# A change to a kernel

A Trainium2 kernel in Tile for eight cores. Each change is traced through the code before it is run; then its result is given, and at the end why.

## The inputs

From the reference program:

~~~python
D_MODEL = 1024
BATCH = 1
SEQ = 1024
DEPTH = 1
DILATED_PATTERNS = ((128, 1), (512, 4), (2048, 16))
N_GROUPS = len(DILATED_PATTERNS)
HEADS_PER_GROUP = 4
N_HEADS_A = N_GROUPS * HEADS_PER_GROUP
HEAD_DIM = 128
QKV_WIDTH = N_HEADS_A * HEAD_DIM
ATTN_OUT = HEADS_PER_GROUP * HEAD_DIM
CONV_DIM = D_MODEL
CONV_WIDTH = 31
D_FF = 2816
FFN_CONV_WIDTH = 3
N_BUCKETS = 32
MAX_DISTANCE = 2048
IN_WIDTH = 3 * QKV_WIDTH + 2 * CONV_DIM + 2 * D_MODEL
RMS_EPS = 1e-6
LN_EPS = 1e-5
NEG_INF = -1e30
kernel_name = "hybrid_dilated_attn_conformer_convffn"
_drawn_inputs = setup_float32
def setup_float32(seed: int = 0) -> dict:
    key = jax.random.key(0)
    ks = jax.random.split(key, 24)
    f32 = jnp.float32
    nrm = lambda k, shape, scale: jax.random.normal(k, shape, f32) * scale
    gain = lambda k, shape: 1.0 + 0.05 * jax.random.normal(k, shape, f32)
    return {
        "x": jax.random.normal(ks[0], (BATCH, SEQ, D_MODEL), f32),
        "w_in": nrm(ks[1], (DEPTH, D_MODEL, IN_WIDTH), D_MODEL ** -0.5),
        "b_gate": nrm(ks[2], (DEPTH, 2 * D_MODEL), 0.02),
        "rel_bias": nrm(ks[3], (N_BUCKETS, N_HEADS_A), 0.5),
        "w_attn_out": nrm(ks[4], (DEPTH, ATTN_OUT, D_MODEL), ATTN_OUT ** -0.5),
        "conv_dw_w": nrm(ks[5], (DEPTH, CONV_WIDTH, CONV_DIM), CONV_WIDTH ** -0.5),
        "conv_dw_b": nrm(ks[6], (DEPTH, CONV_DIM), 0.02),
        "conv_ln_g": gain(ks[7], (DEPTH, CONV_DIM)),
        "conv_ln_b": nrm(ks[8], (DEPTH, CONV_DIM), 0.02),
        "conv_pw_w": nrm(ks[9], (DEPTH, CONV_DIM, D_MODEL), CONV_DIM ** -0.5),
        "w_out": nrm(ks[10], (DEPTH, D_MODEL, D_MODEL), D_MODEL ** -0.5),
        "norm_mix_pre": gain(ks[11], (DEPTH, D_MODEL)),
        "norm_mix_post": gain(ks[12], (DEPTH, D_MODEL)),
        "norm_ffn_pre": gain(ks[13], (DEPTH, D_MODEL)),
        "norm_ffn_post": gain(ks[14], (DEPTH, D_MODEL)),
        "w_up": nrm(ks[15], (DEPTH, D_MODEL, 2 * D_FF), D_MODEL ** -0.5),
        "ffn_conv_w": nrm(ks[16], (DEPTH, FFN_CONV_WIDTH, 2 * D_FF), FFN_CONV_WIDTH ** -0.5),
        "ffn_conv_b": nrm(ks[17], (DEPTH, 2 * D_FF), 0.02),
        "w_down": nrm(ks[18], (DEPTH, D_FF, D_MODEL), D_FF ** -0.5),
    }
def setup_float32(seed=0):
    import zlib
    import numpy as np
    out = dict(_drawn_inputs(seed))
    spreads = {}
    factors = {'b_gate': 8.0, 'conv_ln_b': 3.492, 'ffn_conv_b': 3.476}
    for name, (base, spread) in spreads.items():
        noise = np.random.default_rng([zlib.crc32(name.encode()), seed]).standard_normal(out[name].shape)
        drawn = base * np.exp(spread * noise) if base else spread * noise
        out[name] = __import__('jax').numpy.asarray(drawn.astype(out[name].dtype))
    for name, factor in factors.items():
        out[name] = (out[name] * factor).astype(out[name].dtype)
    return out
def setup_inputs():
    return {k: jnp.asarray(v).astype(jnp.bfloat16) for k, v in setup_float32(0).items()}
~~~

## The kernel

This version passes the check below.

~~~python
from contextlib import ExitStack
import math
import numpy as np
import ml_dtypes
import concourse.bass as bass
import concourse.tile as tile
import concourse.replica_groups as rgs
from concourse import mybir
BF = mybir.dt.bfloat16
F32 = mybir.dt.float32
ACT = mybir.ActivationFunctionType
ALU = mybir.AluOpType
AX = mybir.AxisListType
GROUPS = [list(range(8))]
P = 128
K8 = 8
TK = 130
ARMS = 512
NPE = 13
NDV = 13
NPO = 5
TAGS = {
    "wglu": "xs_b", "crecv": "an", "ohs": "w_ao", "bc": "w_pw0", "tg": "sendC", "xo_h": "cs", "xo_tok": "t1", "g_post": "cs",
    "x1": "recv_c", "mixed": "hoT", "x1t": "sq", "fin": "tz", "h2": "zc", "h2n": "hoT", "nmu2": "rv", "var": "rv",
    "wd0": "w_g0", "wd1": "w_g1", "wd2": "w_g2", "wd3": "w_g3", "wd4": "w_pw0", "wd5": "w_pw1",
    "fu": "th", "accP": "th", "every0": "w_ao", "every1": "w_o0", "ft": "accD", "dg": "pT1", "R": "pe1", "hN": "xs_a", "jk0": "pe0", "jk1": "pe1",
    "wu0": "wu0", "wu1": "hT", "wu2": "xs_b", "wu3": "wk", "wu4": "wv", "wu5": "xs_a", "wu6": "wq", "wu7": "diag",
    "wu8": "wu0", "wu9": "hT", "wu10": "xs_b",
    "ac0": "qT", "ac1": "kT", "ac2": "kv0", "ad0": "vt", "ad1": "pT0", "ad2": "pT1", "ge0": "B", "ge1": "cn", "ge2": "sendC",
}
BUFS = {"sq": 2, "rv": 2}
XN = ("pe0", "pe1", "pT0", "pT1")
XW = 640
def input_shard_spec():
    return {}
def _bucket(d):
    me = 16
    df = np.maximum(d, 1).astype(np.float32)
    large = me + (np.log(df / np.float32(me)) / np.float32(math.log(2048 / me)) * np.float32(16)).astype(np.int32)
    large = np.minimum(large, 31)
    return np.where(d < me, d, large)
def _onehot():
    tab = np.zeros((33, 5 * XW), np.float32)
    for t in range(5):
        for y in range(XW):
            dl = 511 - y
            if t == 0:
                d, r = 2 * dl, 1
            elif t == 1:
                d, r = 2 * dl - 1, 1
            elif t == 2:
                d, r = 2 * dl + 1, 1
            elif t == 3:
                d, r = 2 * dl, 4
            else:
                d, r = 2 * dl, 16
            ok = d >= 0 and d % r == 0 and d // r <= 128
            tab[int(_bucket(np.array([d]))[0]) if ok else 32, t * XW + y] = 1.0
    return tab.astype(ml_dtypes.bfloat16)
def kernel(tc, ins, outs):
    nc = tc.nc
    V, S, T, G, Q = nc.vector, nc.scalar, nc.tensor, nc.gpsimd, nc.sync
    st = ExitStack()
    pid = nc.partition_id()
    par = pid % 2
    oth = (pid + 1) % 2
    slot = pid // 2
    x = ins["x"]
    w_in = ins["w_in"][0]
    out = outs[0][0]
    ident_c = nc.inline_tensor(np.eye(128).astype(ml_dtypes.bfloat16), name="ident_c")
    rev_c = nc.inline_tensor(np.eye(128)[::-1].astype(ml_dtypes.bfloat16), name="rev_c")
    oh_c = nc.inline_tensor(_onehot(), name="oh_c")
    hm = np.ones((8, 128), np.float32)
    hm[0] = 0.0
    hm_c = nc.inline_tensor(hm, name="hm_c")
    dram = st.enter_context(tc.tile_pool(name="dr", bufs=1, space=bass.MemoryType.DRAM))
    sb = st.enter_context(tc.tile_pool(name="sb", bufs=1))
    def mk(shape, dt, name, tag=None, bufs=1):
        return sb.tile(list(shape), dt, name=name, tag=TAGS.get(name, tag or name), bufs=BUFS.get(TAGS[name], 1) if name in TAGS else bufs)
    hT = mk([P, K8, 512], BF, name="hT")
    wq3 = [mk([P, K8, 3, P], BF, name="w" + c) for c in "qkv"]
    diag = mk([P, NPE, P], BF, name="diag")
    cn = mk([P, 30 + 1024], BF, name="cn")
    B = mk([P, 1408], BF, name="B")
    ident = mk([P, P], BF, name="ident")
    rev = mk([P, P], BF, name="rev")
    vecA = mk([P, 8], F32, name="vecA")
    vecB = mk([P, 32], F32, name="vecB")
    ones = mk([P, P], BF, name="ones")
    vecT = mk([P, 232], F32, name="vecT")
    xoT = mk([P, K8, TK], BF, name="xoT")
    hoT = mk([P, K8, TK], BF, name="hoT")
    recv_c = mk([P, K8, TK], BF, name="recv_c")
    recv_a = mk([P, K8, 65], BF, name="recv_a")
    hmask = mk([P, 1], F32, name="hmask")
    V.memset(ones[:], 1.0 / 1024)
    I32 = mybir.dt.int32
    MAGIC = float(0x5F3759DF)
    HS = math.sqrt(0.375)
    def rsqrt(out, v, n, name):
        y = mk([P, n], F32, name="qy" + name, tag="qy" + str(n), bufs=2)
        a = mk([P, n], F32, name="qa" + name, tag="qa" + str(n), bufs=2)
        V.tensor_scalar(out=y[:].bitcast(I32), in0=v.bitcast(I32), scalar1=-0.5, scalar2=MAGIC, op0=ALU.mult, op1=ALU.add)
        V.scalar_tensor_tensor(out=a[:], in0=y[:], scalar=HS, in1=y[:], op0=ALU.mult, op1=ALU.mult)
        V.tensor_tensor(out=a[:], in0=a[:], in1=v, op=ALU.mult)
        V.scalar_tensor_tensor(out=a[:], in0=a[:], scalar=-HS * 10.0 / 3.0, in1=a[:], op0=ALU.add, op1=ALU.mult)
        V.scalar_tensor_tensor(out=out, in0=a[:], scalar=1.875, in1=y[:], op0=ALU.add, op1=ALU.mult)
    st.enter_context(tc.manual_schedule(engines={mybir.EngineType.PE, mybir.EngineType.Activation, mybir.EngineType.DVE, mybir.EngineType.SP}))
    def rows(ap):
        return ap.rearrange("(r c) -> r c", c=P)
    xr = x[0].rearrange("(l two) d -> two l d", two=2)
    xs = mk([P, 4, 1024], BF, name="xs_a")
    wglu = mk([P, K8, 2, 2 * P], BF, name="wglu")
    wv = w_in[:, 0:4608].rearrange("(k p) (s j c) -> j p k s c", p=P, s=9, j=4)
    wg = w_in[:, 4608:6656].rearrange("(k p) (s j c) -> j p k s c", p=P, s=2, j=4)
    vec0 = mk([8, P], BF, name="vec0")
    vec1 = mk([32, P], BF, name="vec1")
    vec2 = mk([128, P], BF, name="vec2")
    vec3 = mk([96, P], BF, name="vec3")
    rbj = mk([33, 3], BF, name="rbj")
    xo_tok = mk([P, 1024], BF, name="xo_tok")
    xo_h = mk([2, 1024], BF, name="xo_h")
    ohs = mk([33, 4 * XW], BF, name="ohs")
    bc = mk([1, 4 * XW], BF, name="bc")
    big = []
    def ld(out, in_, depth=3):
        d = Q.dma_start(out=out, in_=in_)
        if len(big) >= depth:
            tc.add_manual_dep(d.ins, big[-depth].ins.name, mybir.DependencyInfo(mybir.DependencyClass.Sync, mybir.DependencyReason.DATA), reason="bound the load backlog")
        big.append(d)
    S.dma_start(out=ident[:], in_=ident_c[:])
    S.dma_start(out=vec0[:], in_=rows(ins["norm_mix_pre"][0]))
    for n in range(4):
        ld(out=xs[:, n, :], in_=xr[bass.ds(par, 1), n * P:(n + 1) * P, :].rearrange("o l d -> (o l) d"))
    for h in range(4):
        for s in (1, 0):
            ld(out=wglu[:, 2 * h:2 * h + 2, s, :], in_=wg[bass.ds(slot, 1), :, 2 * h:2 * h + 2, s, :].rearrange("o p k c -> (o p) k c"), depth=5)
    glu_last = big[-1]
    for s in (6, 7, 8, 3, 0, 4, 1, 5, 2):
        ld(out=wq3[s // 3][:, :, s % 3, :], in_=wv[bass.ds(slot, 1), :, :, s, :].rearrange("o p k c -> (o p) k c"))
    V.memset(rbj[:], -1e30)
    G.dma_start(out=rbj[0:32, :], in_=ins["rel_bias"].rearrange("b (g j) -> j b g", j=4)[bass.ds(slot, 1), :, :].rearrange("o b g -> (o b) g"), allow_slow_non_contiguous=True)
    gl = G.dma_start(out=rev[:], in_=rev_c[:])
    tc.add_manual_dep(gl.ins, glu_last.ins.name, mybir.DependencyInfo(mybir.DependencyClass.Sync, mybir.DependencyReason.DATA), reason="the GLU weights go first")
    G.dma_start(out=ohs[:, 0:XW], in_=oh_c[:, 0:XW])
    G.dma_start(out=ohs[:, XW:2 * XW], in_=oh_c[:, :].rearrange("b (t y) -> t b y", t=5)[bass.ds(par + 1, 1), :, :].rearrange("o b y -> (o b) y"))
    G.dma_start(out=ohs[:, 2 * XW:4 * XW], in_=oh_c[:, 3 * XW:5 * XW])
    G.dma_start(out=vec1[1:32, :], in_=ins["conv_dw_w"][0].rearrange("t (j c) -> j t c", c=P)[bass.ds(pid, 1), :, :].rearrange("o t c -> (o t) c"))
    G.dma_start(out=vec1[0:1, :], in_=rows(ins["conv_dw_b"][0])[bass.ds(pid, 1), :])
    wz = mk([P, 512], BF, name="wz")
    V.memset(wz[:], 0.0)
    def warm(n, pw_):
        for _ in range(n):
            T.matmul(pw_[:], lhsT=wz[:, 0:P], rhs=wz[:], start=True, stop=True)
    ps_cm = tc.tile_pool(name="ps", bufs=1, space=bass.MemoryType.PSUM)
    ps = ps_cm.__enter__()
    def mm_ps(shape=(P, 512), dt=F32):
        return ps.tile(list(shape), dt, name="mm", tag="mm", bufs=3)
    def tr_ps(shape):
        return ps.tile(list(shape), BF, name="tr", tag="tr", bufs=1)
    tv = mm_ps([P, 8], BF)
    T.transpose(tv[:], vec0[:], ident[0:8, 0:8])
    V.tensor_copy(out=vecA[:], in_=tv[:])
    gpre = vecA[:, 0:8]
    lng = vecT[:, 0:8]
    lnb = vecT[:, 8:16]
    gpost = vecT[:, 16:24]
    bgate = vecT[:, 24:40]
    gffn = vecT[:, 40:48]
    fcw = vecT[:, 48:180]
    fcb = vecT[:, 180:224]
    dww = vecB[:, 1:32]
    dwb = mk([P, 1], F32, name="dwb")
    def vec1_cm():
        tv1 = mm_ps([P, 32], BF)
        T.transpose(tv1[:], vec1[:], ident[0:32, 0:32])
        V.tensor_scalar(out=vecB[:], in0=tv1[:], scalar1=0.5, scalar2=None, op0=ALU.mult)
        V.tensor_copy(out=dwb[:], in_=tv1[:, 0:1])
        for t0, t1_ in ((0, 6), (6, NPE)):
            G.tensor_tensor(out=diag[:, t0:t1_, :], in0=ident[:].unsqueeze(1).to_broadcast([P, t1_ - t0, P]),
                            in1=dww[:, t0:t1_].unsqueeze(2).to_broadcast([P, t1_ - t0, P]), op=ALU.mult)
    scr = dram.tile([1, 4 * XW], BF, name="scr")
    cuts = sorted(set(range(0, 4 * XW, 512)) | set(range(0, 4 * XW, XW)) | {4 * XW})
    bps = {}
    def bias_mm(h):
        bps[h] = ps.tile([P, 1536], F32, name="bps", tag="sp", bufs=1)
        for a, b in zip(cuts, cuts[1:]):
            if (a >= 1536) == (h == 1):
                g = (0, 0, 1, 2)[a // XW]
                T.matmul(bps[h][0:1, a - 1536 * h:b - 1536 * h], lhsT=rbj[:, g:g + 1], rhs=ohs[:, a:b], start=True, stop=True, skip_group_check=True)
    def bias_ev(h):
        a, b = ((0, 1536), (1536, 4 * XW))[h]
        S.copy(out=bc[0:1, a:b], in_=bps[h][0:1, 0:b - a])
    def bias_st():
        S.dma_start(out=scr[:], in_=bc[:])
    def bias_ld():
        for (c, t, tt) in ((0, 0, 1), (256, 1, 1), (512, 2, 2), (896, 3, 3)):
            n = 128 * (tt + 1)
            off = t * XW + 511 - 128 * tt - 127
            a0 = scr[0, off:off + n]
            Q.dma_start(out=B[:, c:c + n], in_=bass.AP(a0.tensor, a0.offset, [[1, P], [1, n]]))
    G.dma_start(out=xo_tok[:], in_=x[0][bass.ds(pid * 128, 128), :])
    G.dma_start(out=xo_h[:], in_=x[0][bass.ds(((pid + 7) % 8) * 128 + 126, 2), :])
    V.memset(vec2[:], 0.0)
    G.dma_start(out=vec2[0:8, :], in_=rows(ins["conv_ln_g"][0]))
    G.dma_start(out=vec2[8:16, :], in_=rows(ins["conv_ln_b"][0]))
    G.dma_start(out=vec2[16:24, :], in_=rows(ins["norm_mix_post"][0]))
    G.dma_start(out=vec2[24:40, :], in_=rows(ins["b_gate"][0]))
    G.dma_start(out=vec2[40:48, :], in_=rows(ins["norm_ffn_pre"][0]))
    fw = ins["ffn_conv_w"][0].flatten().rearrange("(r c) -> r c", c=P)
    G.dma_start(out=vec2[48:128, :], in_=fw[0:80, :])
    G.dma_start(out=vec3[0:52, :], in_=fw[80:132, :])
    G.dma_start(out=vec3[52:96, :], in_=rows(ins["ffn_conv_b"][0]))
    G.dma_start(out=hmask[:], in_=hm_c[:].rearrange("r (p o) -> r p o", o=1)[bass.ds(pid, 1), :, :].rearrange("r p o -> (r p) o"), allow_slow_non_contiguous=True)
    epsT = mk([P, 1], F32, name="epsT")
    V.memset(epsT[:], 1e-6)
    ssx = mk([P, 4], F32, name="ssx")
    rsx = mk([P, 4], F32, name="rsx")
    def sumsq(n, e):
        junk = mk([P, 1024], BF, name="junk", tag=XN[n % 4])
        if e is V:
            V.tensor_tensor_reduce(out=junk[:], in0=xs[:, n, :], in1=xs[:, n, :], op0=ALU.mult, op1=ALU.add, scale=1.0 / 1024, scalar=0.0, accum_out=ssx[:, n:n + 1])
        else:
            S.activation(out=junk[:], in_=xs[:, n, :], func=ACT.Square, scale=1.0 / 32, accum_out=ssx[:, n:n + 1])
    def rstd4():
        S.activation(out=rsx[:], in_=ssx[:], func=ACT.Abs_reciprocal_sqrt, bias=epsT[:])
    PG = {}
    c2 = mk([P, 2, 512], BF, name="c2")
    crecv = mk([P, 512], BF, name="crecv")
    kvr = mk([P, 2, 512], BF, name="kvr")
    cn2 = cn[:, 30:30 + 1024].rearrange("p (l two) -> p two l", two=2)
    tgs = {}
    def glu_ev1(b):
        pv, pg = PG[b]
        tg = tgs[b] = mk([P, 512], BF, name="tg", tag="tg", bufs=2)
        V.tensor_tensor(out=pg[:], in0=pg[:], in1=R[:], op=ALU.mult)
        S.activation(out=tg[:], in_=pg[:], func=ACT.Tanh, scale=0.5)
    def glu_ev2(b):
        pv, pg = PG[b]
        V.scalar_tensor_tensor(out=c2[:, b, :], in0=tgs[b][:], scalar=1.0, in1=pv[:], op0=ALU.add, op1=ALU.mult)
        V.tensor_tensor(out=c2[:, b, :], in0=c2[:, b, :], in1=R[:], op=ALU.mult)
    cc_cm = tc.collective(replica_groups=GROUPS, shared_outs=[crecv[:], kvr[:], recv_c[:], recv_a[:]], sems=4)
    cc = cc_cm.__enter__()
    def pair_send(i, dst, src_of):
        for arm in tc.SwitchCoreId([mybir.EngineType.Pool], n=ARMS):
            rank = arm.logical % 8
            phys = rgs.logical_to_physical_core_id(arm.logical - rank + (rank ^ 1), arm.node_id_4)
            mask = rgs.get_dma_mask_from_physical(arm.pa.phys, phys)
            assert bin(mask).count("1") == 16
            to = rgs.CoreAddress.from_physical(phys)
            cc.remote_dma(dst, src_of(rank % 2), remote_sem=cc.sems[i], pid=to.pnc, routing_id=to.rid, dma_engine_mask=mask)
        cc.wait_inc(cc.sems[i], 16, acquire=[dst])
    def a2a(i, dst, src):
        inc = cc.remote_dma_broadcast_einops(dst, src, remote_sem=cc.sems[i], rearrange="R p S f -> S p R f")
        cc.wait_inc(cc.sems[i], inc, acquire=[dst])
    qT = mk([P, 3, 512], BF, name="qT")
    kT = mk([P, 2, 512], BF, name="kT")
    kv0 = mk([P, 2, 512], BF, name="kv0")
    vt = mk([P, 2, 4, P], BF, name="vt")
    def kproj(g):
        pk = mm_ps()
        for k in range(8):
            T.matmul(pk[:], lhsT=wq3[1][:, k, g, :], rhs=hN[:, k, :], start=(k == 0), stop=(k == 7))
        S.copy(out=kv0[:, 0, :] if g == 0 else kT[:, g - 1, :], in_=pk[:])
    def qproj(g):
        pq = mm_ps()
        for k in range(8):
            T.matmul(pq[:], lhsT=wq3[0][:, k, g, :], rhs=hN[:, k, :], start=(k == 0), stop=(k == 7))
        S.mul(out=qT[:, g, :], in_=pq[:], mul=float(128 ** -0.5))
    def vproj(n):
        pvv = mm_ps()
        for k in range(8):
            T.matmul(pvv[:, 0:384], lhsT=hT[:, k, n * P:(n + 1) * P], rhs=wq3[2][:, k, :, :], start=(k == 0), stop=(k == 7))
        S.activation(out=kv0[:, 1, n * P:(n + 1) * P], in_=pvv[:, 0:128], func=ACT.Copy, scale=rsx[:, n:n + 1])
        S.activation(out=vt[:, :, n, :], in_=pvv[:, 128:384].rearrange("p (g c) -> p g c", g=2), func=ACT.Copy, scale=rsx[:, n:n + 1])
    V.memset(cn[:, 0:30], 0.0)
    pre = mk([P, 1], F32, name="pre")
    S.activation(out=pre[:], in_=epsT[:], func=ACT.Abs_reciprocal_sqrt)
    sumsq(0, S)
    sumsq(1, V)
    sumsq(2, S)
    tpa = ps.tile([P, 6, 512], BF, name="tpa", tag="sp", bufs=1)
    tpb = mm_ps([P, 2, 512], BF)
    tk = [tpb[:, k, :] for k in range(2)] + [tpa[:, k, :] for k in range(6)]
    for n in range(4):
        for k in range(8):
            T.transpose(tk[k][:, n * P:(n + 1) * P], xs[:, n, k * P:(k + 1) * P], ident[:])
    sumsq(3, S)
    rstd4()
    for k in (2, 5):
        S.activation(out=hT[:, k, :], in_=tk[k], func=ACT.Copy, scale=gpre[:, k:k + 1])
    def hev(k):
        V.tensor_scalar(out=hT[:, k, :], in0=tk[k], scalar1=gpre[:, k:k + 1], scalar2=None, op0=ALU.mult)
    for k in (0, 1, 3, 4):
        hev(k)
    dg = mk([P, 4, P], BF, name="dg")
    for n in range(4):
        V.tensor_scalar(out=dg[:, n, :], in0=ident[:], scalar1=rsx[:, n:n + 1], scalar2=1024.0, op0=ALU.mult, op1=ALU.mult)
    for k in (6, 7):
        hev(k)
    R = mk([P, 512], BF, name="R")
    pg0 = ps.tile([P, 512], F32, name="pg", tag="tr", bufs=1)
    pv0 = ps.tile([P, 512], F32, name="pv", tag="po", bufs=1)
    pg1 = mm_ps()
    pv1 = mm_ps()
    PG[0], PG[1] = (pv0, pg0), (pv1, pg1)
    def glu_mm(pp, k, s, b):
        T.matmul(pp[:], lhsT=wglu[:, k, s, b * P:(b + 1) * P], rhs=hT[:, k, :], start=(k == 0), stop=(k == 7))
    for k in range(8):
        glu_mm(pg0, k, 1, 0)
        glu_mm(pv0, k, 0, 0)
        glu_mm(pg1, k, 1, 1)
        if k == 5:
            pR = mm_ps()
            T.matmul(pR[:], lhsT=ones[:], rhs=dg[:].rearrange("p n c -> p (n c)"), start=True, stop=True)
            S.copy(out=R[:], in_=pR[:])
    for k in range(8):
        glu_mm(pv1, k, 0, 1)
    hN = mk([P, K8, 512], BF, name="hN")
    wup = ins["w_up"][0].rearrange("(k p) (s c) -> p k s c", p=P, s=2)
    wdn = ins["w_down"][0].rearrange("(k p) c -> p k c", p=P)
    WU, WD = {}, {}
    def load_up(j, b0, nb):
        w = mk([P, K8, 2, nb * P], BF, name="wu%d" % j)
        for s in range(2):
            for h in range(nb // 2):
                ld(out=w[:, :, s, h * 256:(h + 1) * 256], in_=wup[:, :, s, b0 * P + h * 256:b0 * P + (h + 1) * 256])
        for b in range(nb):
            WU[b0 + b] = (w, b * P)
    def load_down(j):
        nb = min(4, 22 - 4 * j)
        w = mk([P, nb, 1024], BF, name="wd%d" % j)
        for h in range(0, nb, 2):
            ld(out=w[:, h:h + 2, :], in_=wdn[:, 4 * j + h:4 * j + h + 2, :])
        for b in range(nb):
            WD[4 * j + b] = w[:, b, :]
    def tiles(n):
        tl = []
        lo = max(0, n - 1)
        for kk in range(lo, n + 1):
            tl.append((0, 0, kk, 0 + kk - (n - 1), 0))
        for kk in range(lo, n + 1):
            tl.append((0, 1, kk, 2 + kk - (n - 1), 3))
        for kk in range(max(0, n - 2), n + 1):
            tl.append((1, 2, kk, 4 + kk - (n - 2), 1))
        for kk in range(0, n + 1):
            tl.append((2, 3, kk, 7 + kk - (n - 3), 2))
        return tl
    KK = {0: kv0[:, 0, :], 1: kvr[:, 0, :], 2: kT[:, 0, :], 3: kT[:, 1, :]}
    VV = {0: lambda t: kv0[:, 1, t * P:(t + 1) * P], 3: lambda t: kvr[:, 1, t * P:(t + 1) * P],
          1: lambda t: vt[:, 0, t, :], 2: lambda t: vt[:, 1, t, :]}
    SP, PEX, RL, PT, NT = {}, {}, {}, {}, {}
    def scores(n):
        tl = tiles(n)
        sp = ps.tile([P, 1536], F32, name="sp", tag="sp", bufs=1)
        def runs(key):
            r = []
            for i, e in enumerate(tl):
                if r and i % 4 != 0 and key(tl[i - 1], e):
                    r[-1][1] += 1
                else:
                    r.append([i, 1])
            return r
        for i, c in runs(lambda a, b: b[3] == a[3] + 1):
            T.matmul(sp[:, i * P:(i + c) * P], lhsT=rev[:], rhs=B[:, tl[i][3] * P:(tl[i][3] + c) * P],
                     start=(i % 4 == 0), stop=False, skip_group_check=True)
        for i, c in runs(lambda a, b: b[1] == a[1] and b[2] == a[2] + 1):
            g, kr, kk = tl[i][0], tl[i][1], tl[i][2]
            T.matmul(sp[:, i * P:(i + c) * P], lhsT=qT[:, g, n * P:(n + 1) * P], rhs=KK[kr][:, kk * P:(kk + c) * P],
                     start=False, stop=True, skip_group_check=True)
        W = len(tl) * P
        nm = mk([P, 1], F32, name="nm", tag="nm", bufs=2)
        SP[n], NT[n] = sp, nm
        V.tensor_reduce(out=nm[:], in_=sp[:, 0:W], axis=AX.X, op=ALU.max, negate=True)
    def sexp(n):
        sp, nm, W = SP[n], NT[n], len(tiles(n)) * P
        pe = mk([P, 1408], BF, name="pe", tag="pe%d" % (n % 2))
        l = mk([P, 1], F32, name="l", tag="l", bufs=2)
        S.activation(out=pe[:, 0:W], in_=sp[:, 0:W], func=ACT.Exp, bias=nm[:], scale=1.0, accum_out=l[:])
        PEX[n], RL[n] = pe, l
    def pscale(n):
        W = len(tiles(n)) * P
        rl = mk([P, 1], F32, name="rl", tag="rl", bufs=2)
        V.reciprocal(out=rl[:], in_=RL[n][:])
        V.tensor_scalar(out=PEX[n][:, 0:W], in0=PEX[n][:, 0:W], scalar1=rl[:], scalar2=None, op0=ALU.mult)
    def ptr(n):
        nt = len(tiles(n))
        pT = mk([P, 11, P], BF, name="pT", tag="pT%d" % (n % 2))
        PT[n] = pT
        h = (nt + 1) // 2
        for c0, c1, w in ((0, h, 0), (h, nt, 1)):
            tp = tr_ps([P, K8, P]) if w == 0 else mm_ps([P, K8, P], BF)
            for i in range(c0, c1):
                T.transpose(tp[:, i - c0, :], PEX[n][:, i * P:(i + 1) * P], ident[:])
            if w == 0 or n != 1:
                S.copy(out=pT[:, c0:c1, :], in_=tp[:, 0:c1 - c0, :])
            else:
                V.tensor_copy(out=pT[:, c0:c1, :], in_=tp[:, 0:c1 - c0, :])
    def pvm(n):
        tl = tiles(n)
        nt = len(tl)
        po = ps.tile([P, P], F32, name="po", tag="po", bufs=1)
        for i, e in enumerate(tl):
            T.matmul(po[:], lhsT=VV[e[4]](e[2]), rhs=PT[n][:, i, :], start=(i == 0), stop=(i == nt - 1))
        (S.copy if n >= 2 else V.tensor_copy)(out=sendA[:, 2 * n:2 * n + 2, 1:65], in_=po[:].rearrange("p (r i) -> p r i", r=2))
    def conv(h):
        pc = mm_ps()
        for t in range(NPE):
            T.matmul(pc[:], lhsT=diag[:, t, :], rhs=cn[:, h * 512 + t:h * 512 + t + 512], start=(t == 0), stop=(t == NPE - 1))
        return pc
    def conv_ev(h, pc):
        V.scalar_tensor_tensor(out=sendC[:, 4 * h:4 * h + 4, 2:TK], in0=pc[:].rearrange("p (r i) -> p r i", r=4), scalar=dwb[:],
                               in1=accD[:, h * 512:(h + 1) * 512].rearrange("p (r i) -> p r i", r=4), op0=ALU.add, op1=ALU.add)
    def taps(a, b):
        for t in range(a, b):
            src = cn[:, t:t + 1024]
            if t == NPE:
                V.tensor_scalar(out=accD[:], in0=src, scalar1=dww[:, t:t + 1], scalar2=None, op0=ALU.mult)
            else:
                V.scalar_tensor_tensor(out=accD[:], in0=src, scalar=dww[:, t:t + 1], in1=accD[:], op0=ALU.mult, op1=ALU.add)
    ptn = [NPE + NDV]
    def ptap():
        t = ptn[0]
        ptn[0] += 1
        for h in range(2):
            hs = slice(h * 512, h * 512 + 512)
            src = cn[:, t + h * 512:t + h * 512 + 512]
            if t == NPE + NDV:
                S.activation(out=accP[:, hs], in_=src, func=ACT.Copy, scale=dww[:, t:t + 1])
            else:
                tp_ = mk([P, 512], F32, name="tp_", tag=("zc", "tz", "cs", "t1")[2 * (t % 2) + h])
                S.activation(out=tp_[:], in_=src, func=ACT.Copy, scale=dww[:, t:t + 1])
                G.tensor_tensor(out=accP[:, hs], in0=accP[:, hs], in1=tp_[:], op=ALU.add)
    def rstd_cm(pq, eps, name):
        v = mk([P, TK], F32, name="rv" + name, tag="rv", bufs=2)
        V.tensor_scalar(out=v[:], in0=pq, scalar1=eps, scalar2=None, op0=ALU.add)
        r = mk([P, TK], BF, name="rr" + name, tag="rr", bufs=2)
        rsqrt(r[:], v[:], TK, name)
        return r
    def rstd_act(pq, name):
        r = mk([P, TK], BF, name="rr" + name, tag="rr", bufs=2)
        S.activation(out=r[:], in_=pq, func=ACT.Abs_reciprocal_sqrt, bias=epsT[:])
        return r
    def bcast(r):
        return r[:].unsqueeze(1).to_broadcast([P, K8, TK])
    def ownprep1():
        tpo = tr_ps([P, K8, P])
        for k in range(8):
            T.transpose(tpo[:, k, :], xo_tok[:, k * P:(k + 1) * P], ident[:])
        S.copy(out=xoT[:, :, 2:TK], in_=tpo[:])
        tph = mm_ps([P, K8, P], BF)
        for k in range(8):
            T.transpose(tph[:, k, 0:2], xo_h[:, k * P:(k + 1) * P], ident[0:2, 0:2])
        S.activation(out=xoT[:, :, 0:2], in_=tph[:, :, 0:2], func=ACT.Copy, scale=hmask[:])
        sq = mk([P, K8, TK], BF, name="sq", tag="sq", bufs=2)
        S.activation(out=sq[:], in_=xoT[:], func=ACT.Square)
        return sq
    def ownprep1b():
        for k in range(8):
            S.activation(out=hoT[:, k, :], in_=xoT[:, k, :], func=ACT.Copy, scale=gpre[:, k:k + 1])
    def ownprep2(sq):
        pq = mm_ps()
        for k in range(8):
            T.matmul(pq[:, 0:TK], lhsT=ones[:], rhs=sq[:, k, :], start=(k == 0), stop=(k == 7))
        r0 = rstd_cm(pq[:, 0:TK], 1e-6, "0")
        V.tensor_tensor(out=hoT[:], in0=hoT[:], in1=bcast(r0), op=ALU.mult)
    def gate(o0, o1):
        for o in range(o0, o1):
            pg = mm_ps()
            for k in range(8):
                T.matmul(pg[:, 0:TK], lhsT=w_g[o // 4][:, k, (o % 4) * P:(o % 4 + 1) * P], rhs=hoT[:, k, :], start=(k == 0), stop=(k == 7))
            S.activation(out=th[:, o, :], in_=pg[:, 0:TK], func=ACT.Tanh, bias=bgate[:, o:o + 1], scale=0.5)
    def ln1():
        sqc = mk([P, K8, TK], BF, name="sqc", tag="sq", bufs=2)
        S.activation(out=sqc[:], in_=recv_c[:], func=ACT.Square)
        return sqc
    def ln1b(sqc):
        pm = mm_ps()
        for k in range(8):
            T.matmul(pm[:, 0:TK], lhsT=ones[:], rhs=recv_c[:, k, :], start=(k == 0), stop=(k == 7))
        pq2 = mm_ps()
        for k in range(8):
            T.matmul(pq2[:, 0:TK], lhsT=ones[:], rhs=sqc[:, k, :], start=(k == 0), stop=(k == 7))
        S.copy(out=mub[:], in_=pm[:, 0:TK])
        V.tensor_copy(out=mu[:], in_=pm[:, 0:TK])
        nmu2 = mk([P, TK], F32, name="nmu2")
        V.scalar_tensor_tensor(out=nmu2[:], in0=mu[:], scalar=-1.0, in1=mu[:], op0=ALU.mult, op1=ALU.mult)
        var = mk([P, TK], F32, name="var")
        V.scalar_tensor_tensor(out=var[:], in0=pq2[:, 0:TK], scalar=1e-5, in1=nmu2[:], op0=ALU.add, op1=ALU.add)
        lnv.append(var)
    lnv = []
    def lnr1():
        V.tensor_tensor(out=zc[:], in0=recv_c[:], in1=bcast(mub), op=ALU.subtract)
    def lnr2():
        rsqrt(rc[:], lnv[0][:], TK, "c")
    def ln2():
        for hs in (slice(0, 4), slice(4, 8)):
            V.tensor_tensor(out=zc[:, hs, :], in0=zc[:, hs, :], in1=rc[:].unsqueeze(1).to_broadcast([P, 4, TK]), op=ALU.mult)
        for k in (6, 7):
            S.activation(out=zc[:, k, :], in_=zc[:, k, :], func=ACT.Identity, scale=lng[:, k:k + 1], bias=lnb[:, k:k + 1])
        for h in range(2):
            for k in range(4 * h, 4 * h + 4 - 2 * h):
                V.tensor_scalar(out=zc[:, k, :], in0=zc[:, k, :], scalar1=lng[:, k:k + 1], scalar2=lnb[:, k:k + 1], op0=ALU.mult, op1=ALU.add)
            S.activation(out=tz[:, 4 * h:4 * h + 4, :], in_=zc[:, 4 * h:4 * h + 4, :], func=ACT.Tanh)
    def ln3(h):
        hs = slice(4 * h, 4 * h + 4)
        V.scalar_tensor_tensor(out=cs[:, hs, :], in0=tz[:, hs, :], scalar=1.0, in1=zc[:, hs, :], op0=ALU.add, op1=ALU.mult)
    def an_cp():
        V.tensor_copy(out=an[:].rearrange("p s (i two) -> p s two i", two=2), in_=recv_a[:].rearrange("p (s two) i -> p s two i", two=2))
    def pw():
        for b0 in (0, 3, 6):
            b1 = min(8, b0 + 3)
            py = mm_ps((P, 3, TK))
            for h in range(2):
                for o in range(b0, b1):
                    for k in range(4 * h, 4 * h + 4):
                        T.matmul(py[:, o - b0, :], lhsT=w_pw[k // 4][:, k % 4, o * P:(o + 1) * P], rhs=cs[:, k, :],
                                 start=(k == 0 and o == b0), stop=(k == 7), skip_group_check=True)
            if b0 == 3:
                an_cp()
            V.scalar_tensor_tensor(out=t1[:, b0:b1, :], in0=th[:, 8 + b0:8 + b1, :], scalar=1.0, in1=py[:, 0:b1 - b0, :], op0=ALU.add, op1=ALU.mult)
    glu_ev1(0)
    glu_ev1(1)
    glu_ev2(0)
    glu_ev2(1)
    pair_send(0, crecv[:], lambda p: c2[:, 1 - p, :])
    sendA = mk([P, 8, 65], BF, name="sendA")
    sendC = mk([P, 8, TK], BF, name="sendC")
    V.memset(sendA[:, 0, 0:1], 0.0)
    V.memset(sendC[:, 0, 0:2], 0.0)
    S.copy(out=cn2[:, bass.ds(par, 1), :].rearrange("p o l -> p (o l)"), in_=c2[:, bass.ds(par, 1), :].rearrange("p o l -> p (o l)"))
    bias_mm(0)
    bias_ev(0)
    vec1_cm()
    vproj(0)
    for k in range(8):
        V.tensor_tensor(out=hN[:, k, :], in0=hT[:, k, :], in1=R[:], op=ALU.mult)
    vproj(1)
    bias_mm(1)
    bias_ev(1)
    bias_st()
    vproj(2)
    S.copy(out=cn2[:, bass.ds(oth, 1), :].rearrange("p o l -> p (o l)"), in_=crecv[:])
    vproj(3)
    kproj(0)
    w_g = [mk([P, K8, 512], BF, name="w_g%d" % i) for i in range(4)]
    w_pw = [mk([P, 4, 1024], BF, name="w_pw%d" % i) for i in range(2)]
    w_ao = mk([P, 4, 1024], BF, name="w_ao")
    w_o = [mk([P, 4, 1024], BF, name="w_o%d" % i) for i in range(2)]
    wgt = w_in[:, 6656:8704].rearrange("(k p) c -> p k c", p=P)
    for i in range(4):
        for h in range(2):
            ld(out=w_g[i][:, 4 * h:4 * h + 4, :], in_=wgt[:, 4 * h:4 * h + 4, i * 512:(i + 1) * 512])
        if i == 0:
            bias_ld()
    for i in range(2):
        for h in range(2):
            ld(out=w_pw[i][:, 2 * h:2 * h + 2, :], in_=ins["conv_pw_w"][0].rearrange("(k p) c -> p k c", p=P)[:, 4 * i + 2 * h:4 * i + 2 * h + 2, :])
    for h in range(2):
        ld(out=w_ao[:, 2 * h:2 * h + 2, :], in_=ins["w_attn_out"][0].rearrange("(k p) c -> p k c", p=P)[:, 2 * h:2 * h + 2, :])
    for i in range(2):
        for h in range(2):
            ld(out=w_o[i][:, 2 * h:2 * h + 2, :], in_=ins["w_out"][0].rearrange("(k p) c -> p k c", p=P)[:, 4 * i + 2 * h:4 * i + 2 * h + 2, :])
    for j in range(3):
        load_up(j, 2 * j, 2)
    accD = mk([P, 1024], F32, name="accD")
    taps(NPE, NPE + 6)
    pair_send(1, kvr[:], lambda p: kv0[:])
    accP = mk([P, 1024], F32, name="accP")
    ptap()
    qproj(0)
    ptap()
    sq0 = ownprep1()
    mu = mk([P, TK], F32, name="mu")
    mub = mk([P, TK], BF, name="mub")
    rc = mk([P, TK], BF, name="rc")
    kproj(1)
    ptap()
    tvc = tr_ps([P, 224])
    T.transpose(tvc[:, 0:128], vec2[:], ident[:])
    T.transpose(tvc[:, 128:224], vec3[:], ident[0:96, 0:96])
    V.tensor_copy(out=vecT[:, 0:224], in_=tvc[:])
    gffb = mk([P, 8], BF, name="gffb")
    V.tensor_copy(out=gffb[:], in_=tvc[:, 40:48])
    V.tensor_scalar(out=vecT[:, 0:40], in0=vecT[:, 0:40], scalar1=0.5, scalar2=None, op0=ALU.mult)
    qproj(1)
    ownprep1b()
    taps(NPE + 6, NPE + 8)
    ownprep2(sq0)
    kproj(2)
    ptap()
    qproj(2)
    ptap()
    for j in (3, 4):
        load_up(j, 2 * j, 2)
    taps(NPE + 8, NPE + 10)
    scores(0)
    sexp(0)
    pc0 = conv(0)
    taps(NPE + 10, NPE + 12)
    scores(1)
    sexp(1)
    pscale(0)
    taps(NPE + 12, NPE + NDV)
    V.tensor_tensor(out=accD[:], in0=accD[:], in1=accP[:], op=ALU.add)
    th = mk([P, 16, TK], BF, name="th")
    cs = mk([P, K8, TK], BF, name="cs")
    t1 = mk([P, K8, TK], BF, name="t1")
    zc = mk([P, K8, TK], BF, name="zc", tag="zc", bufs=1)
    tz = mk([P, K8, TK], BF, name="tz", tag="tz", bufs=1)
    conv_ev(0, pc0)
    pc1 = conv(1)
    ptr(0)
    conv_ev(1, pc1)
    V.tensor_copy(out=sendC[:, 1:8, 0:2], in_=sendC[:, 0:7, 128:130])
    a2a(2, recv_c[:], sendC[:])
    pscale(1)
    pvm(0)
    gate(0, 2)
    scores(2)
    ptr(1)
    gate(2, 4)
    sexp(2)
    pvm(1)
    gate(4, 6)
    load_down(0)
    sqc = ln1()
    pscale(2)
    scores(3)
    ptr(2)
    gate(6, 7)
    ln1b(sqc)
    sexp(3)
    pvm(2)
    lnr1()
    pscale(3)
    lnr2()
    gate(7, 9)
    ptr(3)
    load_down(1)
    load_up(5, 10, 2)
    gate(9, 11)
    pvm(3)
    S.copy(out=sendA[:, 1:8, 0:1], in_=sendA[:, 0:7, 64:65])
    a2a(3, recv_a[:], sendA[:])
    cc_cm.__exit__(None, None, None)
    ln2()
    gate(11, 14)
    ln3(0)
    ln3(1)
    gate(14, 16)
    S.activation(out=pre[:], in_=epsT[:], func=ACT.Abs_reciprocal_sqrt)
    load_down(2)
    load_up(6, 12, 2)
    load_up(7, 14, 2)
    load_down(3)
    an = mk([P, 4, TK], BF, name="an")
    pw()
    g_post = mk([P, 1024], BF, name="g_post")
    Q.dma_start(out=g_post[:], in_=ins["norm_ffn_post"][0:1, :].to_broadcast([P, 1024]))
    mixed = mk([P, K8, TK], BF, name="mixed")
    t2 = mk([P, K8, TK], BF, name="t2", tag="tz", bufs=1)
    for b0 in (0, 3, 6):
        b1 = min(8, b0 + 3)
        py = mm_ps((P, 3, TK))
        for o in range(b0, b1):
            for k in range(4):
                T.matmul(py[:, o - b0, :], lhsT=w_ao[:, k, o * P:(o + 1) * P], rhs=an[:, k, :], start=(k == 0), stop=(k == 3))
        V.scalar_tensor_tensor(out=t2[:, b0:b1, :], in0=th[:, b0:b1, :], scalar=1.0, in1=py[:, 0:b1 - b0, :], op0=ALU.add, op1=ALU.mult)
        V.tensor_tensor(out=mixed[:, b0:b1, :], in0=t1[:, b0:b1, :], in1=t2[:, b0:b1, :], op=ALU.add)
    ones4 = mk([P, P], BF, name="ones4")
    V.memset(ones4[:], 0.25 / 1024)
    wm = ps.tile([P, 512], F32, name="warm", tag="tr", bufs=1)
    pr = ps.tile([P, 512], F32, name="pr", tag="po", bufs=1)
    po2 = [mm_ps() for b in range(3)]
    sqo = mk([P, K8, TK], BF, name="sqo", tag="sq", bufs=2)
    for b in range(3):
        b0, b1 = 3 * b, min(8, 3 * b + 3)
        for ks in (range(6), range(6, 8)):
            for o in range(b0, b1):
                for k in ks:
                    T.matmul(po2[b][:, (o - b0) * TK:(o - b0 + 1) * TK], lhsT=w_o[k // 4][:, k % 4, o * P:(o + 1) * P], rhs=mixed[:, k, :],
                             start=(k == 0 and o == b0), stop=(k == 7), skip_group_check=True)
        S.activation(out=sqo[:, b0:b1, :], in_=po2[b][:, 0:(b1 - b0) * TK].rearrange("p (o t) -> p o t", t=TK), func=ACT.Square)
        for o in range(b0, b1):
            V.tensor_scalar(out=t1[:, o, :], in0=po2[b][:, (o - b0) * TK:(o - b0 + 1) * TK], scalar1=gpost[:, o:o + 1], scalar2=None, op0=ALU.mult)
        V.tensor_scalar(out=t1[:, b0:b1, 0:2], in0=t1[:, b0:b1, 0:2], scalar1=hmask[:], scalar2=None, op0=ALU.mult)
    for k in range(8):
        T.matmul(pr[:, 0:TK], lhsT=ones4[:], rhs=sqo[:, k, :], start=(k == 0), stop=(k == 7))
    warm(9, wm)
    r1 = rstd_act(pr[:, 0:TK], "1")
    x1 = mk([P, K8, TK], BF, name="x1")
    sq2 = mk([P, K8, TK], BF, name="sq2", tag="sq", bufs=2)
    h2 = mk([P, K8, TK], BF, name="h2", tag="zc", bufs=1)
    HS2 = (slice(0, 4), slice(4, 8))
    rb = r1[:].unsqueeze(1).to_broadcast([P, 4, TK])
    for hs in HS2:
        V.tensor_tensor(out=t1[:, hs, :], in0=t1[:, hs, :], in1=rb, op=ALU.mult)
    for hs in HS2:
        V.tensor_tensor(out=x1[:, hs, :], in0=t1[:, hs, :], in1=xoT[:, hs, :], op=ALU.add)
        S.activation(out=sq2[:, hs, :], in_=x1[:, hs, :], func=ACT.Square)
    for hs in HS2:
        V.tensor_tensor(out=h2[:, hs, :], in0=x1[:, hs, :], in1=gffb[:, hs].unsqueeze(2).to_broadcast([P, 4, TK]), op=ALU.mult)
    RAW = 2
    h2n = mk([P, K8, TK], BF, name="h2n")
    every = [mk([P, 4, 1024], BF, name="every%d" % i) for i in range(2)]
    x1t = mk([P, 1024], BF, name="x1t")
    ps_cm.__exit__(None, None, None)
    ps2 = st.enter_context(tc.tile_pool(name="ps2", bufs=1, space=bass.MemoryType.PSUM))
    py = [ps2.tile([P, 512], F32, name="py%d" % c, tag="big%d" % c, bufs=1) for c in range(2)]
    FA = {}
    R2 = {}
    PU = {}
    def up_mm(i):
        w, co = WU[i]
        if i < 20:
            pu = ps2.tile([P, 2, TK], F32, name="pu", tag="pu", bufs=5)
            PU[i] = [pu[:, 0, :], pu[:, 1, :], pu]
        else:
            PU[i] = [ps2.tile([P, 2, TK], F32, name="pu", tag="pu", bufs=5)[:, 0, :] for s in range(2)]
        for s in range(2):
            for k in range(8):
                T.matmul(PU[i][s], lhsT=w[:, k, s, co:co + P], rhs=(h2 if i < RAW else h2n)[:, k, :], start=(k == 0), stop=(k == 7))
    def up_r2(i):
        V.tensor_tensor(out=PU[i][2][:], in0=PU[i][2][:], in1=R2[0][:].unsqueeze(1).to_broadcast([P, 2, TK]), op=ALU.mult)
    def up_ac(i):
        ac = [mk([P, P], F32, name="a%s%d" % ("cd"[s], i % 3)) for s in range(2)]
        FA[i] = ac
        for s in range(2):
            ch = s * 22 + i
            S.activation(out=ac[s][:], in_=PU[i][s][:, 2:TK], func=ACT.Identity, bias=fcb[:, ch:ch + 1], scale=fcw[:, 88 + ch:89 + ch])
        for s, t in ((0, 1), (1, 1), (0, 0), (1, 0)) if i < 20 else ((0, 1), (0, 0), (1, 1), (1, 0)):
            ch = s * 22 + i
            V.scalar_tensor_tensor(out=ac[s][:], in0=PU[i][s][:, t:t + P], scalar=fcw[:, t * 44 + ch:t * 44 + ch + 1], in1=ac[s][:], op0=ALU.mult, op1=ALU.add)
    def up_blk(i):
        up_mm(i)
        up_ac(i)
    def act_blk(i):
        ac = FA[i]
        ge = mk([P, P], F32, name="ge%d" % (i % 3))
        S.activation(out=ge[:], in_=ac[0][:], func=ACT.Gelu_apprx_tanh)
        f = mk([P, P], BF, name="f", tag="f", bufs=5)
        (G if i < 21 else V).tensor_tensor(out=f[:], in0=ge[:], in1=ac[1][:], op=ALU.mult)
        FA[i] = f
    def down_blk(i):
        for c in range(2):
            T.matmul(py[c][:], lhsT=FA[i][:], rhs=WD[i][:, c * 512:(c + 1) * 512], start=(i == 0), stop=(i == 21))
    LAG = 4
    up_mm(0)
    pr2 = ps2.tile([P, 512], F32, name="pr2", tag="st", bufs=1)
    for k in range(8):
        T.matmul(pr2[:, 0:TK], lhsT=ones[:], rhs=sq2[:, k, :], start=(k == 0), stop=(k == 7))
    R2[0] = rstd_act(pr2[:, 0:TK], "2")
    up_mm(1)
    V.tensor_tensor(out=h2n[:], in0=h2[:], in1=bcast(R2[0]), op=ALU.mult)
    up_r2(0)
    up_r2(1)
    up_ac(0)
    S.activation(out=pre[:], in_=epsT[:], func=ACT.Gelu_apprx_tanh)
    up_ac(1)
    for i in range(22):
        if i >= RAW:
            up_blk(i)
        if i == 6:
            tpx = ps2.tile([P, K8, P], BF, name="tpx", tag="st", bufs=1)
            for k in range(8):
                T.transpose(tpx[:, k, :], x1[:, k, 2:TK], ident[:])
            S.copy(out=x1t[:], in_=tpx[:].rearrange("p k c -> p (k c)"))
        if i >= 1:
            act_blk(i - 1)
        if i >= LAG:
            down_blk(i - LAG)
        if i in (1, 3, 5):
            load_up(8 + i // 2, 16 + (i // 2) * 2, 2)
            if i < 5:
                load_down(4 + i // 2)
    act_blk(21)
    S.activation(out=pre[:], in_=epsT[:], func=ACT.Abs_reciprocal_sqrt)
    sst = mk([P, 1], F32, name="sst")
    ssy = mk([P, 2], F32, name="ssy")
    ft = mk([P, 2, 512], F32, name="ft")
    for i0, i1 in ((22 - LAG, 21), (21, 22)):
        for c in range(2):
            for i in range(i0, i1):
                T.matmul(py[c][:], lhsT=FA[i][:], rhs=WD[i][:, c * 512:(c + 1) * 512], start=False, stop=(i == 21))
    for c in range(2):
        jk = mk([P, 512], BF, name="jk%d" % c)
        S.activation(out=jk[:], in_=py[c][:], func=ACT.Square, scale=1.0 / 32, accum_out=ssy[:, c:c + 1])
        V.tensor_tensor(out=ft[:, c, :], in0=py[c][:], in1=g_post[:, c * 512:(c + 1) * 512], op=ALU.mult)
        if c == 0:
            V.tensor_scalar(out=sst[:], in0=ssy[:, 0:1], scalar1=1e-6, scalar2=None, op0=ALU.add)
    ry = mk([P, 1], F32, name="ry")
    S.activation(out=ry[:], in_=ssy[:, 1:2], func=ACT.Abs_reciprocal_sqrt, bias=sst[:])
    fin = mk([P, 1024], BF, name="fin")
    fu = mk([P, 512], BF, name="fu")
    S.activation(out=fu[:], in_=ft[:, 1, :], func=ACT.Copy, scale=ry[:])
    V.scalar_tensor_tensor(out=fin[:, 0:512], in0=ft[:, 0, :], scalar=ry[:], in1=x1t[:, 0:512], op0=ALU.mult, op1=ALU.add)
    V.tensor_tensor(out=fin[:, 512:1024], in0=fu[:], in1=x1t[:, 512:1024], op=ALU.add)
    POOL, SPE = mybir.EngineType.Pool, mybir.EngineType.SP
    orow = out.rearrange("(r p) f -> p r f", p=P)
    with tc.collective(replica_groups=GROUPS, shared_outs=[every[0][:], every[1][:]], sems=7) as cc:
        for arm in tc.SwitchCoreId([POOL, SPE], n=ARMS):
            node = arm.node_id_4
            rank = arm.logical % 8
            base = arm.logical - rank
            phys = [rgs.logical_to_physical_core_id(base + r, node) for r in range(8)]
            mask = [rgs.get_dma_mask_from_physical(phys[r], phys[0]) for r in range(8)]
            if rank != 0:
                to = rgs.CoreAddress.from_physical(phys[0])
                cc.remote_dma(every[rank // 4][:, rank % 4, :], fin[:], remote_sem=cc.sems[rank - 1], pid=to.pnc, routing_id=to.rid, dma_engine_mask=mask[rank])
            else:
                cc.wait_entry_barrier(synchronizes=[every[0][:], every[1][:]])
                Q.dma_start(out=orow[:, 0, :], in_=fin[:])
                for r in (1, 2, 4, 5, 6, 3, 7):
                    e = every[r // 4][:, r % 4, :]
                    cc.wait_inc(cc.sems[r - 1], bin(mask[r]).count("1"), acquire=[e])
                    Q.dma_start(out=orow[:, r, :], in_=e)
    st.close()
~~~

## The check

Each version is built for the chip and then run in the instruction-level simulator with its race detector on. The run must end, and the outputs must be finite and agree with the reference within bounds. A version can fail by a data race, a semaphore race, a deadlock, NaN or inf, wrong values, a read of memory that it has not written, or a refusal by the build. The simulator fills memory that was never written with NaN and refuses most reads of bytes that still belong to an earlier tile. Tile gives a tile its slot at its first write; tiles of one tag take their slots in the order in which the code first writes them, while other ready work may be reordered; a deadlock over slots is found when the kernel is built.

## Change 1, to the kernel above

~~~diff
--- before.py
+++ after.py
@@ -19,6 +19,7 @@
 NPE = 13
 NDV = 13
 NPO = 5
+NE = 5
 TAGS = {
     "wglu": "xs_b", "crecv": "an", "ohs": "w_ao", "bc": "w_pw0", "tg": "sendC", "xo_h": "cs", "xo_tok": "t1", "g_post": "cs",
     "x1": "recv_c", "mixed": "hoT", "x1t": "sq", "fin": "tz", "h2": "zc", "h2n": "hoT", "nmu2": "rv", "var": "rv",
@@ -419,6 +420,16 @@
                 V.tensor_scalar(out=accD[:], in0=src, scalar1=dww[:, t:t + 1], scalar2=None, op0=ALU.mult)
             else:
                 V.scalar_tensor_tensor(out=accD[:], in0=src, scalar=dww[:, t:t + 1], in1=accD[:], op0=ALU.mult, op1=ALU.add)
+    def par_view(ap, q):
+        return ap.rearrange("p (m two) -> p two m", two=2)[:, bass.ds(q, 1), :].rearrange("p o m -> p (o m)")
+    def half_taps(a, b, mine):
+        for t in range(a, b):
+            q = par if mine == (t % 2 == 0) else oth
+            o, src = par_view(accD[:], q), par_view(cn[:, t:t + 1024], q)
+            if t == NPE:
+                V.tensor_scalar(out=o, in0=src, scalar1=dww[:, t:t + 1], scalar2=None, op0=ALU.mult)
+            else:
+                V.scalar_tensor_tensor(out=o, in0=src, scalar=dww[:, t:t + 1], in1=o, op0=ALU.mult, op1=ALU.add)
     ptn = [NPE + NDV]
     def ptap():
         t = ptn[0]
@@ -536,6 +547,8 @@
     vproj(0)
     for k in range(8):
         V.tensor_tensor(out=hN[:, k, :], in0=hT[:, k, :], in1=R[:], op=ALU.mult)
+    accD = mk([P, 1024], F32, name="accD")
+    half_taps(NPE, NPE + NE, True)
     vproj(1)
     bias_mm(1)
     bias_ev(1)
@@ -564,8 +577,8 @@
             ld(out=w_o[i][:, 2 * h:2 * h + 2, :], in_=ins["w_out"][0].rearrange("(k p) c -> p k c", p=P)[:, 4 * i + 2 * h:4 * i + 2 * h + 2, :])
     for j in range(3):
         load_up(j, 2 * j, 2)
-    accD = mk([P, 1024], F32, name="accD")
-    taps(NPE, NPE + 6)
+    half_taps(NPE, NPE + NE, False)
+    taps(NPE + NE, NPE + 6)
     pair_send(1, kvr[:], lambda p: kv0[:])
     accP = mk([P, 1024], F32, name="accP")
     ptap()
@@ -628,14 +641,14 @@
     sqc = ln1()
     pscale(2)
     scores(3)
+    ln1b(sqc)
     ptr(2)
     gate(6, 7)
-    ln1b(sqc)
     sexp(3)
     pvm(2)
     lnr1()
+    lnr2()
     pscale(3)
-    lnr2()
     gate(7, 9)
     ptr(3)
     load_down(1)
~~~

### Trace

1. The diff, hunk by hunk.
 - `NE = 5`: a new constant, used only by the new calls.
 - `par_view` and `half_taps`: new helpers on `V`. They touch `accD` (F32, 1024 columns, tag "accD"), `cn` (BF, 1054 columns) and `dww`, with a register offset `bass.ds(q, 1)`.
 - After the `hN` loop: `accD = mk(...)` moves up and `half_taps(13, 18, True)` is added before `vproj(1)`.
 - At the old place of `accD`: `taps(13, 19)` becomes `half_taps(13, 18, False)` and `taps(18, 19)`.
 - `ln1b(sqc)` moves ahead of `ptr(2)` and `lnr2()` ahead of `pscale(3)`. These touch the tags "mm", "tr", "rv", and `mu`, `mub`, `rc`.

2. Operand shapes. `cn[:, t:t + 1024]` viewed as "p (m two) -> p two m" and cut by `bass.ds(q, 1)` gives [128, 512] with element step 2 and start t + q. The largest t is 17, so the last column is 17 + 1 + 1022 = 1040, inside 1054. `accD[:]` gives [128, 512] F32 with step 2 and start q. Offsets are whole elements, so they meet the alignment rule of the Trainium skill's "SBUF — State Buffer" page. All operands are in SBUF and start at partition 0, so two tensor inputs share a quadrant. The scalar `dww[:, t:t + 1]` is [P, 1] F32. Output and `in1` are the identical view `o`, not a shifted overlap. Register offsets on a free dimension already occur in `cn2[:, bass.ds(par, 1), :]`, there on ScalarE. Whether the builder accepts the same on VectorE has no printed counterexample. No refusal is found here.

3. Which columns of `cn` exist at the early call? `V.memset(cn[:, 0:30], 0.0)` fills the head. `S.copy(out=cn2[:, bass.ds(par, 1), :]...)` fills columns 30 + 2l + par before `bias_mm(0)`. Columns of the other parity arrive only with the copy from `crecv[:]`, after `vproj(2)`. Since 30 is even, an early read must touch only columns whose parity is `par`.
 - t = 13, `mine` True: `t % 2 == 0` is False, so q = oth; columns 13 + 2m + oth have parity par. Good.
 - t = 14: q = par; columns 14 + 2m + par have parity par. Good.
 - t = 17: q = oth; parity par. Good.
 For `mine` False each choice flips and the columns are of parity oth, read after the `crecv` copy. The `cn` reads are therefore covered, and `dww` is produced by `vec1_cm()` two statements earlier.

4. Which halves of `accD` are written at each trip? Call the halves by output parity, E_par and E_oth. First call, True:
 - t = 13 equals `NPE`: `V.tensor_scalar(out=o, ...)` with q = oth writes E_oth.
 - t = 14: `V.scalar_tensor_tensor(out=o, ..., in1=o, op0=ALU.mult, op1=ALU.add)` with q = par. It reads E_par and adds.
 - t = 15: q = oth, reads and writes E_oth.
 - t = 16: q = par, reads and writes E_par.
 - t = 17: q = oth.
 Question: who wrote E_par before t = 14?

5. Searching for that writer. `accD` is made by `mk` immediately before the call, and no memset of it is printed. Its tag is "accD" with one buffer. The only other tile of that tag is `ft` (`"ft": "accD"`), written at the end of the kernel. The old `taps` began with a `tensor_scalar` over all 1024 columns, which initialised both parities. In the split form the only plain store of the first call is t = 13, which covers 512 columns of parity oth. So E_par has no writer: on a core with par = 0, trip t = 14 reads columns 0, 2, ..., 1022 of `accD` while only 1, 3, ..., 1023 hold data. On a core with par = 1 the sets are swapped. Every core does this, on every schedule, because `V` is in the manually scheduled set and issues in code order. The slot has no earlier tile, so these bytes are memory never written, and the simulator holds NaN there.

6. Does the second call hide it? `half_taps(13, 18, False)`:
 - t = 13: `mine == (t % 2 == 0)` is False == False, so q = par, and the `tensor_scalar` branch stores plainly into E_par. The NaN left by t = 14 and t = 16 is overwritten.
 - t = 14: q = oth, adds to E_oth. t = 15: q = par. t = 16: oth. t = 17: par.
 After this E_oth holds taps 13, 15, 17 (early) and 14, 16 (late), which is complete. E_par holds only 13, 15, 17: the own-column contributions of taps 14 and 16 are lost. So even were the unwritten read tolerated, half of the conv outputs would lack two of 31 taps, and that feeds `conv_ev`, `sendC` and the layer norm. The NaN does not persist into the output; it exists between trip t = 14 of the first call and trip t = 13 of the second.

7. Ordering around the new call. The `crecv` copy on `S` writes `cn` after the early `V` reads; Tile tracks that write-after-read. `V` at this point needs `vecB`, itself produced on `V`, and the first `cn2` copy on `S`, both earlier in code. No wait runs backwards, so no cycle. `taps(18, 19)` has t different from `NPE` and accumulates over the full tile after both halves exist.

8. Moved `ln1b(sqc)`. It takes two "mm" tiles (three buffers), then `ptr(2)` takes one "tr" and one "mm". Readers of `pm` and `pq2` are `S.copy` into `mub` and the `V` ops on `mu`, `nmu2` and `var`, all issued within `ln1b`. `ptr(2)` needs `pscale(2)`, issued earlier on `V`. `sqc` comes from `ln1()`, also earlier. The "rv" tag still sees `nmu2` and then `var`. Closed.

9. Moved `lnr2()`. It reads `lnv[0]`, appended by `ln1b`, and writes `rc`, first read in `ln2()`. `pscale(3)` reads `RL[3]` from `sexp(3)`, which precedes both. Closed.

10. Weighing. The certain and earliest fault is trip t = 14 of `half_taps(NPE, NPE + NE, True)`: `in1=o` reads the parity-par half of `accD`, which nothing has written, since with `NPE` = 13 the initialising store covers opposite halves in the two calls. Its NaN is a consequence of that read, and the lost taps 14 and 16 come later still. The forecast is a failure by a read of never-written memory, with a report as NaN on the way the nearest alternative, and wrong values if neither is noticed.

Verdict before the run: it reads memory that it has not written, or goes out of bounds (chance of passing: 3 in 100).

### Result

The version read memory that it had not written, or went out of bounds.

~~~text
concourse.bass_interp.WorkerFailure: Worker process crashed during simulation: 1 (exit code 1), 2 (exit code 1), 3 (exit code 1), 4 (exit code 1), 5 (exit code 1), 6 (exit code 1), 7 (exit code 1), 8 (exit code 1)
Worker 1 raised RuntimeError: Attempt to read data for sbuf tensor accD_866 (id: 59) accessed memory that's uninitialized
(The other workers' errors are in this exception's `raised`, and on stderr.)
~~~

## Trying a fix

Step 5 found this fault: tile `accD_866` in the message is read at t = 14 by `in1=o` on the parity-par half. Both halves need a plain store at t = 13 and 14 of the early call, and the late call must only add, or taps 14 and 16 vanish.

~~~diff
--- before.py
+++ after.py
@@ -427,5 +427,5 @@
             q = par if mine == (t % 2 == 0) else oth
             o, src = par_view(accD[:], q), par_view(cn[:, t:t + 1024], q)
-            if t == NPE:
+            if mine and t < NPE + 2:
                 V.tensor_scalar(out=o, in0=src, scalar1=dww[:, t:t + 1], scalar2=None, op0=ALU.mult)
             else:
~~~

The early call stores oth outputs at t = 13 and par outputs at t = 14, then adds 15 to 17. The late call adds the other five halves, so each output gets every tap from 13 to 17 once, and t = 18 adds over both. No tile or semaphore is added. Remaining risks are the register-offset views on VectorE and the moved layer-norm steps, neither of which shows a cycle; a pass is expected. Chance of passing: 90 in 100.

The patched version passed the check.

The run confirms that the early call's two plain stores end the unwritten read and that the outputs agree with the reference; the patched version was not run on a chip. The patch cures the fault: it changes which trips store, adds no ordering, and gives up no part of the change. No other printed place shows the slip. The moved `ln1b` and `lnr2` passed with the rest but were not run alone.

## Why change 1 failed

The deciding rule is the check's: a VectorE instruction may not read memory that was never written. An accumulating trip reads its own output view through `in1=o`, so each half must be written, by a plain store or a memset, before its first such trip.

The old `taps` was safe because its first trip stored all 1024 columns.

A chip would be harmed too, by the code's own arithmetic: the late store removes the leftover bytes along with taps 14 and 16, so half of the convolution columns would lack two taps.

The trace in hindsight. Steps 4 and 5 decided it, and the recount agrees: on par = 0 the t = 13 store has q = 1 and the t = 14 read has q = 0. Step 6's second fault, the lost taps 14 and 16, never reached the comparison of outputs; the patched version does not have it, since its late call never takes the store branch. Step 2 left open whether the build takes register offsets on VectorE operands; the failing run reached simulation, and the patched version keeps those views and passed, which settles it. Steps 8 and 9, on the moved `ln1b` and `lnr2`, agree with the pass, since both moves stand in the patched version. Step 8 misnames one reader: the `V` op that makes `nmu2` reads `mu`, not `pm` or `pq2`. Step 1 is wrong on the tags: the moved calls take no "tr" tile, and `lnr2()` takes tiles of the tags "qy130" and "qa130", which it leaves out. Step 3 miscounts: `vec1_cm()` stands four statements before the early `half_taps` call, not two, though its order holds.

To carry over. When an accumulation is split into parts, check that each part is initialised, by a plain store or a memset, before the first trip that adds to it, and that no later call stores over a part already holding partial sums.
